# A change to a kernel

A Trainium2 kernel in Tile. Each change is traced through the code before it is run; then its result is given, and at the end why.

## The inputs

From the reference program:

~~~python
D_MODEL = 4096
BATCH = 1
SEQ = 256
DEPTH = 2
N_MEM = 256
REC_WIDTH = 3 * D_MODEL // 4
XA_HEADS = 4
XA_HEAD_DIM = D_MODEL // (4 * XA_HEADS)
XA_WIDTH = XA_HEADS * XA_HEAD_DIM
IN_WIDTH = 2 * REC_WIDTH + 2 * XA_WIDTH
MIX_WIDTH = REC_WIDTH + XA_WIDTH
S5_GROUP = 16
S5_GROUPS = REC_WIDTH // S5_GROUP
S5_STATE = 64
S5_DT_MIN = 1e-3
S5_DT_MAX = 1e-1
LRU_BLOCK = 256
LRU_BLOCKS = REC_WIDTH // LRU_BLOCK
LRU_C = 8.0
CONV_W = 4
N_MIXERS = 2
N_A = (DEPTH + 1) // 2
N_B = DEPTH // 2
EPS = 1e-6
kernel_name = 'hybrid_s5_rglru_memxattn_sandwich'
~~~

The reference program's inputs, by name, type and shape:

~~~text
x: float32 [1, 256, 4096]
mem: float32 [1, 256, 4096]
w_in: float32 [2, 4096, 8192]
w_kv: float32 [2, 4096, 2048]
w_out: float32 [2, 4096, 4096]
pre_norm: float32 [2, 4096]
post_norm: float32 [2, 4096]
mem_norm: float32 [2, 4096]
s5_lam_re: float32 [1, 192, 64]
s5_lam_im: float32 [1, 192, 64]
s5_log_step: float32 [1, 192]
s5_b_re: float32 [1, 192, 64, 16]
s5_b_im: float32 [1, 192, 64, 16]
s5_c_re: float32 [1, 192, 16, 64]
s5_c_im: float32 [1, 192, 16, 64]
s5_d: float32 [1, 3072]
s5_w_glu: float32 [1, 3072, 3072]
s5_b_glu: float32 [1, 3072]
lru_conv_w: float32 [1, 4, 3072]
lru_conv_b: float32 [1, 3072]
lru_w_a: float32 [1, 12, 256, 256]
lru_b_a: float32 [1, 12, 256]
lru_w_x: float32 [1, 12, 256, 256]
lru_b_x: float32 [1, 12, 256]
lru_lam: float32 [1, 3072]
~~~

## The kernel

This version passes the check below. Parts that the changes do not touch are left out, as marked.

~~~python
from collections import deque
from contextlib import ExitStack
import numpy as np
import concourse.bass as bass
import concourse.tile as tile
from concourse import mybir
from concourse._compat import with_exitstack
from concourse.masks import make_identity
F32 = mybir.dt.float32
F32R = mybir.dt.float32r
I32 = mybir.dt.int32
AF = mybir.ActivationFunctionType
ALU = mybir.AluOpType
PSUM = bass.MemoryType.PSUM
DRAM = bass.MemoryType.DRAM
D = 4096
T = 256
E = 3072
XA = 1024
EPS = 1e-6
KD = D // 128
KE = E // 128
KX = XA // 128
NT = 96
BT = 48
TH = T // 2
MAGIC = 12582912.0
SM = {}
# ... lines 29 to 33 left out
SM_W = _o
def size(ap):
    n = 1
    for s in ap.shape[1:]:
        n *= s
    return n
class Trunk:
    def __init__(self, ctx, tc, I, out):
        self.tc, self.nc, self.I, self.out = tc, tc.nc, I, out
# ... lines 43 to 47 left out
        self.step = -6
        self.side = deque()
        self.steps = []
        self.done = set()
        self.fine = False
        self.late = 0
    def _dve(self, c):
        self.dve_t += c
    def tt(self, out, a, b, op):
        self._dve(1.04 * size(out) + 70)
        self.nc.vector.tensor_tensor(out=out, in0=a, in1=b, op=op)
    def add(self, out, a, b):
        self.tt(out, a, b, ALU.add)
    def sub(self, out, a, b):
        self.tt(out, a, b, ALU.subtract)
    def mul(self, out, a, b):
        self.tt(out, a, b, ALU.mult)
    def stt(self, out, a, s, b, op0, op1):
        self._dve(1.04 * size(out) + 130)
        self.nc.vector.scalar_tensor_tensor(out=out, in0=a, scalar=s, in1=b, op0=op0, op1=op1)
    def ts(self, out, a, s1, op0, s2=None, op1=None):
        self._dve(0.55 * size(out) + 70)
        if op1 is None:
            self.nc.vector.tensor_scalar(out=out, in0=a, scalar1=s1, scalar2=None, op0=op0)
        else:
            self.nc.vector.tensor_scalar(out=out, in0=a, scalar1=s1, scalar2=s2, op0=op0, op1=op1)
    def vcopy(self, out, a):
        self._dve(0.7 * size(out) + 70)
        self.nc.vector.tensor_copy(out=out, in_=a)
    def recip(self, out, a):
        self._dve(7 * size(out) + 70)
        self.nc.vector.reciprocal(out=out, in_=a)
    def act(self, out, a, f=AF.Identity, **kw):
        self.act_t += 0.86 * size(out) + 110
        self.nc.scalar.activation(out=out, in_=a, func=f, **kw)
    def acopy(self, out, a):
        self.act_t += 0.86 * size(out) + 110
        self.nc.scalar.copy(out=out, in_=a)
    def mm(self, out, lhsT, rhs, start, stop, cost):
        self.pe_t += cost
        self.nc.tensor.matmul(out, lhsT=lhsT, rhs=rhs, start=start, stop=stop)
    def dma(self, out, in_):
        out, in_ = (a.bitcast(F32) if a.dtype == F32R else a for a in (out, in_))
        self.nc.sync.dma_start(out=out, in_=in_)
    def fill(self):
        if self.pieces:
            self.pieces.popleft()()
    def at(self, k, fn):
        self.due.setdefault(max(k, self.step + self.late), deque()).append(fn)
    def hook(self, i, fn):
        self.hooks.setdefault(i, []).append(fn)
    def setup(self):
        tc, ctx = self.tc, self.ctx
        P = lambda name, bufs, **kw: ctx.enter_context(tc.tile_pool(name=name, bufs=bufs, **kw))
        self.cpool = P("const", 1)
        self.wraw = P("wraw", 3)
# ... lines 104 to 106 left out
        self.ev = P("ev", 3)
        self.stp = P("st", 2)
# ... lines 109 to 111 left out
        self.pm = self.ps_m.tile([128, 2, T], F32, name="pm")
        self.dram = P("dram", 1, space=DRAM)
        dt = lambda n, s, d=F32: self.dram.tile(s, d, name=n, tag=n)
        self.uF = dt("uF", [KE, 128, T])
        self.uHL = dt("uHL", [2, E, T])
        self.gF = dt("gF", [KE, 128, T])
        self.gHL = dt("gHL", [2, KE, 128, T])
        self.sil = dt("sil", [KE, 128, T])
        self.hs = dt("hs", [KE, 128, T])
        self.og = dt("og", [KD, 128, T])
        self.h1 = dt("h1", [KD, 128, T])
        self.qd = [dt(f"qd{i}", [KX, 128, T]) for i in range(2)]
        self.sq = [dt(f"sqd{i}", [KX, 128, T]) for i in range(2)]
        self.kd = [dt(f"kd{i}", [KX, 128, T]) for i in range(2)]
        self.vd = [dt(f"vd{i}", [2, 128, XA]) for i in range(2)]
        c = self.cpool
        self.sm = c.tile([128, SM_W], F32, name="sm")
        self.ones = c.tile([128, 128], F32, name="ones")
        self.ident = c.tile([128, 128], F32, name="ident")
        self.n4sp = c.tile([128, KE], F32, name="n4sp")
        self.acc = c.tile([128, 2, T], F32, name="acc")
        self.rbx = c.tile([128, T], F32, name="rbx")
        self.rbm = c.tile([128, T], F32, name="rbm")
        self.colm = c.tile([128, 2], F32, name="colm")
        self.nc.vector.memset(self.ones, 1.0)
        make_identity(self.nc, self.ident)
    def small(self, name, i, n=1):
        o, w = SM[name]
        return self.sm[:, o + i:o + i + n]
    def acc_square(self, src, first):
        sq = self.stp.tile([128, 2, T], F32, name="sq", tag="sq", bufs=1)
        self.act(sq, src, AF.Square)
        if first:
            self.vcopy(self.acc, sq)
        else:
            self.add(self.acc, self.acc, sq)
    def rstd(self, rb, col, when, then=None):
        nc = self.nc
        st = {}
        def s0():
            ps = self.pm[:, 0, :]
            st["ps"] = ps
            for n in range(2):
                for j in range(2):
                    self.mm(ps[:, n:n + 1], self.acc[:, j, n * 128:n * 128 + 128], self.ones[:, 0:1],
                            j == 0, j == 1, 100)
        def s1():
            v = self.stp.tile([128, 8], F32, name="nv", tag="nv", bufs=2)
            st["v"] = v
            self.ts(v[:, 0:2], st["ps"][:, 0:2], 1.0 / D, ALU.mult, EPS, ALU.add)
            self.act(v[:, 2:4], v[:, 0:2], AF.Sqrt)
            self.act_t += 2700
        def s2():
            v = st["v"]
            self.recip(v[:, 4:6], v[:, 2:4])
            self.mul(v[:, 6:8], v[:, 4:6], v[:, 4:6])
            self.mul(v[:, 6:8], v[:, 6:8], v[:, 0:2])
            self.ts(v[:, 6:8], v[:, 6:8], -0.5, ALU.mult, 1.5, ALU.add)
            self.mul(col, v[:, 4:6], v[:, 6:8])
            dg = self.ev.tile([128, T], F32, name="dg", tag="e1")
            st["dg"] = dg
            for n in range(2):
                self.ts(dg[:, n * 128:n * 128 + 128], self.ident, col[:, n:n + 1], ALU.mult)
        def s3():
            ps = self.pm[:, 0, :]
            st["ps2"] = ps
            for n in range(2):
                self.mm(ps[:, n * 128:n * 128 + 128], self.ones, st["dg"][:, n * 128:n * 128 + 128],
                        True, True, 220)
        def s4():
            self.vcopy(rb, st["ps2"])
            if then is not None:
                then()
        for i, f in zip((1, 2, 3, 5, 6), (s0, s1, s2, s3, s4)):
            self.at(when + i, f)
    def prep(self, src, gain, layer, dst, ks, square=False, last=False, rb=None, col=None):
        st = self.stp.tile([128, 2, T], F32, name="st", tag="st")
        for j, k in enumerate(ks):
            self.dma(st[:, j, :], src[k])
        def go():
            for j, k in enumerate(ks):
                g = self.small(gain, layer * KD + k)
                self.act(dst[:, 0, k, :], st[:, j, :], AF.Identity, scale=g)
                self.stt(dst[:, 1, k, :], st[:, j, :], g, dst[:, 0, k, :].bitcast(F32), ALU.mult, ALU.subtract)
            if square:
                self.acc_square(st, ks[0] == 0)
                if last:
                    self.rstd(rb, col, self.step + 1)
        return go
    def prep_phase(self, start, src, gain, layer, dst, square=False, rb=None, col=None, spacing=1):
        def load(c):
            if c >= KD // 2:
                return
            f = self.prep(src, gain, layer, dst(), (2 * c, 2 * c + 1), square, c == KD // 2 - 1, rb, col)
            def go():
                f()
                load(c + 2)
            self.hook(start + int(c * spacing), go)
        self.hook(start - 3, lambda: load(0))
        self.hook(start - 2, lambda: load(1))
    def add_phase(self, w, nm, ks, operand, evac, mc=4, kc=2, vproj=False, ready=lambda kg: True, m0=0):
        nkg = len(ks) // kc
        for mg in range(nm // mc):
            grp = {}
            for kg in range(nkg):
                self.steps.append(dict(w=w, idx=mg * nkg + kg, mg=mg, kg=kg, nkg=nkg, grp=grp, mc=mc, kc=kc,
                                       ks=ks[kg * kc:kg * kc + kc], operand=operand, evac=evac, v=vproj, m0=m0,
                                       ready=(lambda mg=mg, kg=kg: mg > 0 or ready(kg))))
    def load_w(self, i):
        if not 0 <= i < len(self.steps):
            return
        s = self.steps[i]
        raw = self.wraw.tile([128, 1024], F32, name="raw", tag="raw")
        self.dma(raw, s["w"][s["idx"]])
        s["raw"] = raw
    def split_w(self, i):
        if not 0 <= i < len(self.steps):
            return
        s = self.steps[i]
        raw = s.pop("raw")
        s["hi"], s["lo"] = [], []
        for h in range(2):
            hi = self.whi.tile([128, 512], F32R, name="hi", tag="hi")
            lo = self.wlo.tile([128, 512], F32R, name="lo", tag="lo")
            s["hi"].append(hi)
            s["lo"].append(lo)
            self.acopy(hi, raw[:, h * 512:h * 512 + 512])
            np_ = 2 if self.fine else 1
            for j in range(np_):
                def piece(j=j, h=h, hi=hi, lo=lo, n=512 // np_):
                    c = slice(j * n, j * n + n)
                    r = slice(h * 512 + j * n, h * 512 + j * n + n)
                    self.sub(lo[:, c], raw[:, r], hi[:, c].bitcast(F32))
                self.pieces.append(piece)
    def mm_step(self, i):
        s = self.steps[i]
        if "custom" in s:
            s["custom"](s)
            return
        hi, lo = s["hi"], s["lo"]
        X = s["operand"]()
        grp, mc, kc = s["grp"], s["mc"], s["kc"]
        if s["kg"] == 0:
            if s["v"]:
                grp["acc"] = [self.ps_acc.tile([128, 512], F32, name="acc", tag="acc") for _ in range(2)]
            else:
                grp["acc"] = [self.ps_acc.tile([128, 2, T], F32, name="acc", tag="acc") for _ in range(mc // 2)]
        for kk, k in enumerate(s["ks"]):
            first = s["kg"] == 0 and kk == 0
            last = s["kg"] == s["nkg"] - 1 and kk == kc - 1
            xh, xl = X[:, 0, k, :], X[:, 1, k, :]
            if s["v"]:
                wh, wl = hi[kk], lo[kk]
                for n in range(2):
                    a = grp["acc"][n]
                    r = slice(n * 128, n * 128 + 128)
                    self.mm(a, xh[:, r], wh, first, False, 217)
                    self.mm(a, xl[:, r], wh, False, False, 217)
                    self.mm(a, xh[:, r], wl, False, last, 217)
            else:
                for m in range(mc):
                    a = grp["acc"][m // 2][:, m % 2, :]
                    h, c = (kk * mc + m) // 4, (kk * mc + m) % 4 * 128
                    wh, wl = hi[h][:, c:c + 128], lo[h][:, c:c + 128]
                    self.mm(a, wh, xh, first and m % 2 == 0, False, 109)
                    self.mm(a, wh, xl, False, False, 109)
                    self.mm(a, wl, xh, False, last and m % 2 == 1, 109)
        if s["kg"] == s["nkg"] - 1:
            acc = grp["acc"]
            if s["v"]:
                for n in range(2):
                    self.at(self.step + 1 + (0 if s["m0"] else 2 * n), lambda n=n: s["evac"](s["m0"] + s["mg"], n, acc[n]))
            else:
                for m in range(mc):
                    self.at(self.step + 1 + (max(0, m - 1) if mc != 4 else m), lambda m=m: s["evac"](s["m0"] + s["mg"] * mc + m, acc[m // 2][:, m % 2, :]))
        del s["hi"], s["lo"]
    def run_side(self):
        while self.side and self.dve_t < self.pe_t and self.act_t < self.pe_t:
            self.late = 1
            try:
                if next(self.side[0]) == "wait":
                    return
            except StopIteration:
                self.side.popleft()
            finally:
                self.late = 0
    def run(self):
        n = len(self.steps)
        i = -5
        while i < n or self.due or self.side:
            self.step += 1
            for f in self.hooks.pop(i, ()):
                f()
            q = self.due.pop(self.step, None)
            while q:
                q.popleft()()
                self.fill()
                if not q:
                    q = self.due.pop(self.step, None)
            if not 0 <= i < n or self.steps[i]["ready"]():
                if 0 <= i < n:
                    self.mm_step(i)
                self.split_w(i + 2)
                i += 1
                w = i + 4
            else:
                self.pe_t += 2616
                w = -1
            self.dve_t = max(self.dve_t, self.pe_t - 3000)
            self.act_t = max(self.act_t, self.pe_t - 3000)
            self.run_side()
            while self.pieces:
                self.fill()
            self.load_w(w)
    def e(self, tag, dt=F32):
        return self.ev.tile([128, T], dt, name=tag, tag=tag)
    def ev_u0(self, m, ps):
        u, uh, ul = self.e("e1"), self.e("e2", F32R), self.e("e3", F32R)
        self.mul(u, ps, self.rbx)
        self.acopy(uh, u)
        def b():
            self.sub(ul, u, uh.bitcast(F32))
        def c():
            self.dma(self.uF[m], u)
            self.dma(self.uHL[0, m * 128:m * 128 + 128], uh)
            self.dma(self.uHL[1, m * 128:m * 128 + 128], ul)
            self.done.add(("u", m))
        self.at(self.step + 1, b)
        self.at(self.step + 2, c)
    def ev_silu(self, dst):
        def f(m, ps):
            g, sg, o = self.e("e1"), self.e("e2"), self.e("e3")
            self.mul(g, ps, self.rbx)
            self.act(sg, g, AF.Sigmoid)
            self.at(self.step + 1, lambda: self.mul(o, g, sg))
            self.at(self.step + 2, lambda: self.dma(dst[m], o))
        return f
    def ev_row(self, dst, rb):
        def f(m, ps):
            o = self.e("e1")
            self.mul(o, ps, rb)
            self.at(self.step + 2, lambda: self.dma(dst[m], o))
        return f
    def ev_v(self, dst, tag="sq"):
        def f(half, n, ps):
            o = self.stp.tile([128, 2, T], F32, name=tag, tag=tag, bufs=1 if tag == "sq" else 2).rearrange("p a b -> p (a b)")
            self.act(o, ps, AF.Identity, scale=self.colm[:, n:n + 1])
            self.dma(dst[n, :, half * 512:half * 512 + 512], o)
        return f
    def put_mixed(self, X, k, y):
        self.acopy(X[:, 0, k, :], y)
        self.at(self.step + 1, lambda: self.sub(X[:, 1, k, :], y, X[:, 0, k, :].bitcast(F32)))
    def ev_glu(self, m, ps):
        st = self.stp.tile([128, 2, T], F32, name="st", tag="st")
        self.dma(st[:, 0, :], self.gF[m])
        self.dma(st[:, 1, :], self.sil[m])
        sg, y = self.e("e1"), self.e("e2")
        self.act(sg, ps, AF.Sigmoid, bias=self.small("bglu", m))
        def b():
            self.mul(y, sg, st[:, 0, :])
            self.mul(y, y, st[:, 1, :])
            self.put_mixed(self.B, m, y)
        self.at(self.step + 1, b)
    def ev_out0(self, m, ps):
        o = self.e("e1")
        self.act(o, ps, AF.Identity, scale=self.small("post", m))
        sq = self.e("e2")
        self.act(sq, ps, AF.Square)
        def b():
            if m < 2:
                self.vcopy(self.acc[:, m, :], sq)
            else:
                self.add(self.acc[:, m % 2, :], self.acc[:, m % 2, :], sq)
            if m == KD - 1:
                self.rstd(self.rbx, self.colm2, self.step + 1, then=self.boundary)
                self.boundary_begin()
                self.boundary_load(0)
                self.boundary_load(1)
        self.at(self.step + 1, b)
        self.at(self.step + 2, lambda: self.dma(self.og[m], o))
    def boundary_begin(self):
        self.bdctx = ExitStack()
        self.bd = self.bdctx.enter_context(self.tc.tile_pool(name="bd", bufs=3))
        self.bdl = {}
    def boundary_load(self, c):
        if c >= KD // 2:
            return
        o = self.bd.tile([128, 2, T], F32, name="bo", tag="bo", bufs=2)
        x = self.bd.tile([128, 2, T], F32, name="bx", tag="bx", bufs=2)
        for j in range(2):
            self.dma(o[:, j, :], self.og[2 * c + j])
            self.dma(x[:, j, :], self.I["x"][2 * c + j])
        self.bdl[c] = (o, x)
    def boundary(self):
        self.B = self.big.tile([128, 2, KD, T], F32R, name="Bhn", tag="B")
        rb = self.rbx.unsqueeze(1).to_broadcast([128, 2, T])
        for c in range(KD // 2):
            r = {}
            def f0(c=c, r=r):
                o, x = self.bdl.pop(c)
                h = self.bd.tile([128, 2, T], F32, name="bh", tag="bh", bufs=3)
                r["h"] = h
                self.mul(h, o, rb)
                self.fill()
                self.add(h, h, x)
                self.boundary_load(c + 2)
            def f1(c=c, r=r):
                for j in range(2):
                    k = 2 * c + j
                    self.act(self.B[:, 0, k, :], r["h"][:, j, :], AF.Identity, scale=self.small("pre", KD + k))
                r["sq"] = self.bd.tile([128, 2, T], F32, name="bs", tag="bs", bufs=1)
                self.act(r["sq"], r["h"], AF.Square)
            def f2(c=c, r=r):
                h = r["h"]
                for j in range(2):
                    k = 2 * c + j
                    self.stt(self.B[:, 1, k, :], h[:, j, :], self.small("pre", KD + k),
                             self.B[:, 0, k, :].bitcast(F32), ALU.mult, ALU.subtract)
                if c == 0:
                    self.vcopy(self.acc, r["sq"])
                else:
                    self.add(self.acc, self.acc, r["sq"])
                for j in range(2):
                    self.dma(self.h1[2 * c + j], h[:, j, :])
                if c == KD // 2 - 1:
                    self.rstd(self.rbx2, self.colm2, self.step + 1, then=self.set_rb)
            w = self.step + 1 + 7 * c // 4
            self.at(w, f0)
            self.at(w + 1, f1)
            self.at(w + 2, f2)
    def set_rb(self):
        self.rbx = self.rbx2
        self.bdctx.close()
        self.lru_begin()
    def ev_g1(self, m, ps):
        st = self.stp.tile([128, 2, T], F32, name="st", tag="st")
        self.dma(st[:, 0, :], self.hs[m])
        g, sg = self.e("e1"), self.e("e2")
        self.mul(g, ps, self.rbx)
        self.act(sg, g, AF.Sigmoid)
        def b():
            self.mul(g, g, sg)
            self.mul(g, g, st[:, 0, :])
            self.put_mixed(self.A, m, g)
        self.at(self.step + 1, b)
    def ev_out1(self, m, ps):
        if m == 0:
            self.fin = self.big.tile([128, 2, KD, T], F32, name="Bfin", tag="B")
        o = self.fin[:, 0, m, :]
        self.act(o, ps, AF.Identity, scale=self.small("post", KD + m))
        sq = self.e("e2")
        self.act(sq, ps, AF.Square)
        self.dma(self.fin[:, 1, m, :], self.h1[m])
        def b():
            if m < 2:
                self.vcopy(self.acc[:, m, :], sq)
            else:
                self.add(self.acc[:, m % 2, :], self.acc[:, m % 2, :], sq)
            if m == KD - 1:
                self.rstd(self.rbm, self.colm2, self.step + 1, then=self.final)
        self.at(self.step + 1, b)
    def final(self):
        for c in range(KD // 4):
            k = slice(4 * c, 4 * c + 4)
            rb = self.rbm.unsqueeze(1).to_broadcast([128, 4, T])
            o = self.fin[:, 0, k, :]
            self.mul(o, o, rb)
            self.add(o, o, self.fin[:, 1, k, :])
            self.dma(self.out[k].rearrange("k p t -> p k t"), o)
    def poly(self, p, x, cs):
        self.ts(p, x, cs[0], ALU.mult, cs[1], ALU.add)
        for c in cs[2:]:
            self.mul(p, p, x)
            self.ts(p, p, c, ALU.add)
# ... lines 486 to 560 left out
    def s5(self):
        I, at = self.I, self.at
        es = ExitStack()
        sp = es.enter_context(self.tc.tile_pool(name="s5", bufs=2))
        X0 = self.big.tile([128, 16384], F32, name="Bs5", tag="B")
        XN = BT * 2 * (TH + 1)
        X = X0[:, 0:XN].rearrange("p (n c t) -> p n c t", n=BT, c=2)
        tail = lambda o, n: X0[:, XN + o:XN + o + n]
        cf = sp.tile([128, 7 * NT], F32, name="cf", bufs=1)
        ar, ai, nai, kr, nki, k2r, nk2i = (cf[:, i * NT:(i + 1) * NT] for i in range(7))
        A2 = sp.tile([128, NT, 2, 2], F32, name="A2", bufs=1)
# ... lines 572 to 576 left out
        self.dma(th, I["s5l"][:, 2, :])
        yield "wait"
        yield "wait"
        self.ts(lr, lr, -1e-4, ALU.min)
        yield from self.exp_gen(dt, th, tmp[0:4] + [ki])
# ... lines 582 to 617 left out
        self.mul(t0, ar, ai)
        self.ts(A2[:, :, 0, 1], t0, 2.0, ALU.mult)
        self.ts(A2[:, :, 1, 0], t0, -2.0, ALU.mult)
        self.nc.gpsimd.memset(X[:, :, :, 0:1], 0.0)
        d0s = [sp.tile([128, 128], F32, name=f"d0{i}", tag=f"d0{i}", bufs=1) for i in range(2)]
        for t in d0s:
            self.nc.gpsimd.memset(t, 0.0)
        yield
        st = {}
        def load_h(i):
            if i >= NT // 2 or ("h", i) in st:
                return
            braw = tail(2560 + 512 * (i % 2), 512)
            self.dma(braw, I["s5b"][i])
            stack = sp.tile([128, 2, T], F32R, name="stack", tag="stack")
            src = self.uHL[:, i * 64:i * 64 + 64, :].rearrange("s (j c) t -> s c j t", j=2)
            for s in range(4):
                self.dma(stack[32 * s:32 * s + 32], src[s % 2])
            st["h", i] = [braw, stack, None]
        def split_h(i):
            if i >= NT // 2 or ("h", i) not in st or st["h", i][2] is not None:
                return
            s = st["h", i]
            b = sp.tile([128, 512], F32R, name="bhl", tag="bhl")
            s[2] = b
            self.acopy(b, s[0])
            at(self.step + 1, lambda: self.sub(b[64:128], s[0][64:128], b[64:128].bitcast(F32)))
        def ptmp(n):
            o = 1536 + 512 * (n % 2)
            return (tail(o, 256).rearrange("p (c t) -> p c t", c=2),
                    tail(o + 256, 256).rearrange("p (c t) -> p c t", c=2))
        def x_mm(blk, n):
            i = blk * BT + n
            ps = self.ps_x.tile([128, 2, T], F32, name="psx", tag="x")
            s = st["h", i // 2]
            for c in range(2):
                o = (i % 2) * 256 + c * 128
                self.mm(ps[:, c, :], s[2][:, o:o + 128], s[1][:, i % 2, :], True, True, 109)
            st["x", n] = ps.rearrange("p c (t e) -> p c e t", e=2)
            if i % 2 == 1:
                del st["h", i // 2]
        def x_act(blk, n):
            i = blk * BT + n
            ps = st["x", n]
            p1, p2 = ptmp(n)
            self.act(p1, ps[:, :, 0, :], AF.Identity, scale=ar[:, i:i + 1])
            self.act(p2[:, 0, :], ps[:, 1, 0, :], AF.Identity, scale=nai[:, i:i + 1])
            self.act(p2[:, 1, :], ps[:, 0, 0, :], AF.Identity, scale=ai[:, i:i + 1])
        def x_dve(blk, n):
            ps = st.pop(("x", n))
            p1, p2 = ptmp(n)
            xo = X[:, n, :, 1:]
            self.add(xo, ps[:, :, 1, :], p1)
            self.fill()
            self.add(xo, xo, p2)
        v4 = lambda t: t.rearrange("p (c j m) -> p c j m", c=2, j=4)
        def y_load(ct, part):
            s = st.setdefault(ct, {})
            if part == 0:
                s["craw"] = v4(tail(1536 + 256 * (ct % 2), 256))
                self.dma(s["craw"], I["s5c"][ct])
            elif part == 1:
                s["b2"] = v4(tail(2048 + 256 * (ct % 2), 256))
                self.dma(s["b2"], I["s5b2"][ct])
            else:
                s["u"] = sp.tile([128, T], F32, name="u", tag="u")
                self.dma(s["u"], self.uF[ct])
        def y_coef(ct):
            s = st[ct]
            P = v4(tail(3584, 256))
            Q = v4(sp.tile([128, 256], F32, name="cQ", tag="cQ", bufs=1))
            g = self.nc.gpsimd
            for i, (re, im) in enumerate(((kr, nki), (k2r, nk2i))):
                C = v4(tail(2560 + 512 * (ct % 2) + 256 * i, 256))
# ... lines 692 to 697 left out
        def d0_mm(ct):
            s = st[ct]
            d = self.pm[:, 0, 0:32]
            for k in range(2):
                for j in range(4):
                    self.mm(d[32 * j:32 * j + 32], s["b2"][:, k, j, :], s["C", 0][:, k, j, :], k == 0, k == 1, 66)
        def d0_copy(ct):
            d = d0s[ct % 2]
            for j in range(4):
                r = slice(32 * j, 32 * j + 32)
                self.acopy(d[r, r], self.pm[r, 0, 0:32])
        def y_mm(blk, ct):
            s = st[ct]
            c = ct - blk * (BT // 4)
            ps = self.pm[:, 1, :].rearrange("p (e t) -> p e t", e=2)
            s["y"] = ps
            self.done.add(("ym", ct))
            ue = s["u"].rearrange("p (t e) -> p e t", e=2)[:, 0, :]
            self.mm(ps[:, 0, :], d0s[ct % 2], ue, True, False, 218)
            for e in range(2):
                for k in range(2):
                    for j in range(4):
                        self.mm(ps[32 * j:32 * j + 32, e, :], s["C", 1 - e][:, k, j, :],
                                X[:, c * 4 + j, k, e:e + TH], e == 1 and k == 0, k == 1, 74)
        def y_tasks(blk, ct, S):
            s = st.setdefault(ct, {})
            y = tail(256 * (ct % 4), 256)
            w = tail(1024 + 256 * (ct % 2), 256)
            r = {}
            def f3():
                v = lambda t: t.rearrange("p (t e) -> p e t", e=2)
                self.stt(v(y), v(s["u"]), self.small("d", ct), s["y"], ALU.mult, ALU.add)
            def f4():
                self.act(w, y, AF.Square)
                self.act(w, w, AF.Identity, scale=0.044715, bias=self.ones[:, 0:1])
            def f8():
                r["h"] = sp.tile([128, T], F32R, name="gh", tag="gh", bufs=1)
                self.acopy(r["h"], y)
            def f9():
                gl = sp.tile([128, T], F32R, name="gl", tag="gl", bufs=1)
                self.sub(gl, y, r["h"].bitcast(F32))
                self.dma(self.gF[ct], y)
                self.dma(self.gHL[0, ct], r["h"])
                self.dma(self.gHL[1, ct], gl)
                self.done.add(("g", ct))
                del st[ct]
            at(S - 5, lambda: y_load(ct, 0))
            at(S - 4, lambda: y_load(ct, 1))
            at(S - 2, lambda: y_coef(ct))
            at(S, lambda: y_load(ct, 2))
            at(S, lambda: d0_mm(ct))
            at(S + 1, lambda: d0_copy(ct))
            at(S + 2, lambda: y_mm(blk, ct))
            at(S + 3, f3)
            at(S + 4, f4)
            at(S + 5, lambda: self.mul(w, w, y))
            at(S + 6, lambda: self.act(w, w, AF.Sigmoid, scale=1.5957691216057308))
            at(S + 7, lambda: self.mul(y, y, w))
            at(S + 8, f8)
            at(S + 9, f9)
        for blk in range(NT // BT):
            for n in range(BT + 2):
                i = blk * BT + n
                if n < BT:
                    while ("u", min(blk * (BT // 4) + BT // 4 - 1, (i + 4) // 4)) not in self.done:
                        yield "wait"
                    if ("h", i // 2) not in st:
                        load_h(i // 2)
                        load_h(i // 2 + 1)
                        for _ in range(4):
                            yield "wait"
                    if st["h", i // 2][2] is None:
                        split_h(i // 2)
                        yield "wait"
                        yield "wait"
                if n >= 2:
                    x_dve(blk, n - 2)
                if 1 <= n <= BT:
                    x_act(blk, n - 1)
                if n < BT:
                    x_mm(blk, n)
                    if n % 2 == 1 and n < BT - 4:
                        load_h(i // 2 + 2)
                    if n % 2 == 0 and n < BT - 2:
                        split_h(i // 2 + 1)
                if n % 3 != 2:
                    yield "wait"
                else:
                    yield
            self.done.add(("seq", blk))
            self.fine = True
            c0 = blk * (BT // 4)
            for t in range(1, TH):
                m = sp.tile([128, BT, 2, 2], F32, name="m", tag="m")
                sb = X[:, :, :, t:t + 1].to_broadcast([128, BT, 2, 2])
                self.mul(m, A2[:, blk * BT:blk * BT + BT], sb)
                self.seqfill()
                xt = X[:, :, :, t + 1]
                self.add(xt, xt, m[:, :, 0, :])
                self.seqfill()
                self.add(xt, xt, m[:, :, 1, :])
                self.seqfill()
                yield
            self.fine = False
            self.done.add(("y", blk))
            S = self.step + 6
            for c in range(BT // 4):
                y_tasks(blk, c0 + c, S + 5 * c // 2)
            while ("ym", c0 + BT // 4 - 1) not in self.done:
                yield "wait"
        while ("g", KE - 1) not in self.done:
            yield "wait"
        es.close()
    def seqfill(self):
        if self.pieces:
            self.fill()
        else:
            self._dve(130)
    def attention(self, layer, X):
        es = ExitStack()
        ap = es.enter_context(self.tc.tile_pool(name=f"att{layer}", bufs=2))
        L = {}
        def load(h):
            if h >= 4:
                return
            q = ap.tile([128, 2, T], F32, name="q", tag="q")
            k = ap.tile([128, 2, T], F32, name="k", tag="k")
            v = ap.tile([128, 2, T], F32, name="v", tag="v")
            s = ap.tile([128, 2, T], F32, name="s", tag="s")
            for j in range(2):
                self.dma(q[:, j], self.qd[layer][2 * h + j])
                self.dma(k[:, j], self.kd[layer][2 * h + j])
                self.dma(s[:, j], self.sq[layer][2 * h + j])
                self.dma(v[:, j], self.vd[layer][j, :, h * 256:h * 256 + 256])
            L[h] = (q, k, v, s)
        load(0)
        for _ in range(3):
            yield "wait"
        for h in range(4):
            load(h + 1)
            q, k, v, s = L.pop(h)
            ps = self.ps_x.tile([128, 2, T], F32, name="pss", tag="x")
            for l in range(2):
                for j in range(2):
                    self.mm(ps[:, l, :], q[:, j, l * 128:l * 128 + 128], k[:, j, :], j == 0, j == 1, 432)
            yield "wait"
            p = ap.tile([128, 2, T], F32, name="p", tag="p", bufs=1)
            sc = ap.tile([128, 8], F32, name="sc", tag="sc")
# ... lines 846 to 853 left out
            self.act_t += 2700
            yield "wait"
            self.recip(sc[:, 6:8], sc[:, 4:6])
            for l in range(2):
                self.ts(p[:, l, :], p[:, l, :], sc[:, 6 + l:7 + l], ALU.mult)
            yield "wait"
            yield "wait"
            pT = ap.tile([128, 2, T], F32, name="pT", tag="pT", bufs=1)
            pst = self.ps_x.tile([128, 2, T], F32, name="pst", tag="x")
            for n in range(2):
                for l in range(2):
                    self.pe_t += 214
                    self.nc.tensor.transpose(pst[:, n, l * 128:l * 128 + 128], p[:, l, n * 128:n * 128 + 128],
                                             self.ident)
            yield "wait"
            self.acopy(pT, pst)
            yield "wait"
            yield "wait"
            pso = self.ps_x.tile([128, 2, T], F32, name="pso", tag="x")
            for d in range(2):
                for n in range(2):
                    self.mm(pso[:, d, :], v[:, n, d * 128:d * 128 + 128], pT[:, n, :], n == 0, n == 1, 432)
            yield "wait"
            self.mul(s, s, pso)
            o = X()[:, :, KE + 2 * h:KE + 2 * h + 2, :]
            self.acopy(o[:, 0], s)
            yield "wait"
            self.sub(o[:, 1], s, o[:, 0].bitcast(F32))
            yield
        self.done.add(("att", layer))
        es.close()
    def lru_setup(self):
        lam = self.small("lam", 0, KE)
        lp = self.lp
        s = [lp.tile([128, KE], F32, name=f"ls{i}", tag=f"ls{i}", bufs=1) for i in range(6)]
        ki = lp.tile([128, KE], I32, name="lki", tag="lki", bufs=1)
# ... lines 890 to 907 left out
    def lru_begin(self):
        self.lpctx = ExitStack()
        self.lp = self.lpctx.enter_context(self.tc.tile_pool(name="lru", bufs=2))
        self.side.append(self.lru_setup())
    def lru_block(self, b, G):
        lp, at = self.lp, self.at
        L = self.lru[b] = {}
        cw = lambda t, m: self.small("cw", t * KE + m)
        def load():
            L["u"] = lp.tile([128, 2, T], F32, name="u", tag="u", bufs=1)
            for j in range(2):
                self.dma(L["u"][:, j], self.uF[2 * b + j])
        def c0():
            L["xc"] = lp.tile([128, 2, T], F32, name="xc", tag="xc")
            for j in range(2):
                m = 2 * b + j
                self.act(L["xc"][:, j], L["u"][:, j], AF.Identity, scale=cw(3, m), bias=self.small("cb", m))
        def c1(j):
            xc, u = L["xc"][:, j], L["u"][:, j]
            for s in (1, 2, 3):
                self.stt(xc[:, s:], u[:, :T - s], cw(3 - s, 2 * b + j), xc[:, s:], ALU.mult, ALU.add)
                self.fill()
        def c2():
            L["xhl"] = lp.tile([128, 2, 2, T], F32R, name="xhl", tag="xhl", bufs=1)
            self.acopy(L["xhl"][:, 0], L["xc"])
        def c3():
            self.sub(L["xhl"][:, 1], L["xc"], L["xhl"][:, 0].bitcast(F32))
        def g0(m):
            i = 2 * b + m
            if m == 0:
                L["r"] = lp.tile([128, 2, T], F32, name="r", tag="r", bufs=1)
                L["ig"] = lp.tile([128, 2, T], F32, name="ig", tag="ig", bufs=1)
            r, ig = L["r"][:, m], L["ig"][:, m]
            self.act(r, L["ps"][0][:, m], AF.Sigmoid, bias=self.small("ba", i))
            self.act(ig, L["ps"][1][:, m], AF.Sigmoid, bias=self.small("bx", i))
            self.act(r, r, AF.Tanh, scale=self.n4sp[:, i:i + 1])
        def g1():
            L["q"] = lp.tile([128, 2, T], F32, name="q", tag="q", bufs=1)
            self.ts(L["q"], L["r"], -1.0, ALU.mult, 1.0, ALU.add)
            self.mul(L["xc"], L["ig"], L["xc"])
        def g2():
            self.act(L["ig"], L["r"], AF.Sqrt, scale=-1.0)
            self.act_t += 2700
            self.recip(L["q"][:, 0], L["q"][:, 0])
        def g3():
            self.recip(L["q"][:, 1], L["q"][:, 1])
        def g4():
            L["a"] = lp.tile([128, 2, T], F32, name="a", tag="a", bufs=1)
            self.stt(L["a"], L["r"], 1.0, L["q"], ALU.add, ALU.mult)
            self.fill()
            self.stt(L["ig"], L["q"], 2.0, L["ig"], ALU.mult, ALU.mult)
        def g5():
            self.nc.vector.memset(L["ig"][:, :, 0:1], 1.0)
            self.fill()
            self.mul(L["xc"], L["xc"], L["ig"])
        def g6():
            for m in range(2):
                self._dve(480)
                self.nc.vector.tensor_tensor_scan(out=L["r"][:, m], data0=L["a"][:, m], data1=L["xc"][:, m],
                                                  initial=0.0, op0=ALU.mult, op1=ALU.add)
        def g7():
            for m in range(2):
                self.dma(self.hs[2 * b + m], L["r"][:, m])
            del self.lru[b]
        for k, f in ((-11, load), (-8, c0), (-7, lambda: c1(0)), (-6, lambda: c1(1)), (-5, c2), (-4, c3),
                     ):
            at(G + k, f)
        L["post"] = ((1, lambda: g0(0)), (2, lambda: g0(1)), (3, g1), (4, g2), (5, g3), (6, g4), (7, g5), (8, g6),
                     (9, g7))
    def gate_step(self, s):
        L = self.lru[s["idx"]]
        hi, lo = s["hi"], s["lo"]
        ps = [self.ps_x.tile([128, 2, T], F32, name="psg", tag="x") for _ in range(2)]
# ... lines 981 to 992 left out
        for k, f in L["post"]:
            self.at(self.step + k, f)
    def build(self):
        I, nc = self.I, self.nc
        self.setup()
        c = self.cpool
        self.colm2 = c.tile([128, 2], F32, name="colm2")
        self.rbx2 = c.tile([128, T], F32, name="rbx2")
        self.dma(self.sm, I["small"])
        self.A = self.big.tile([128, 2, KD, T], F32R, name="A", tag="A")
        allk = list(range(KD))
        A, B = (lambda: self.A), (lambda: self.B)
        self.lru = {}
        mark = {}
        self.add_phase(I["w_u0a"], 8, allk, A, self.ev_u0, mc=8, kc=1)
        self.add_phase(I["w_u0b"], 4, allk, A, self.ev_u0, mc=2, kc=4, m0=8)
        self.add_phase(I["w_u0c"], KE - 12, allk, A, self.ev_u0, m0=12)
        self.add_phase(I["w_g0"], KE, allk, A, self.ev_silu(self.sil))
        self.add_phase(I["w_gq0"], KX, allk, A, self.ev_silu(self.sq[0]))
        self.add_phase(I["w_q0"], KX, allk, A, lambda m, ps: self.ev_row(self.qd[0], self.rbx)(m, ps))
        mark["k0"] = len(self.steps)
        self.add_phase(I["w_k0"], KX, allk, A, self.ev_row(self.kd[0], self.rbm))
        self.add_phase(I["w_v0"], KX, allk, A, self.ev_v(self.vd[0]), vproj=True)
        mark["k1"] = len(self.steps)
        self.add_phase(I["w_k1"], KX, allk, A, self.ev_row(self.kd[1], self.rbm))
        self.add_phase(I["w_v1a"], 4, allk, A, self.ev_v(self.vd[1]), vproj=True)
        mark["glu"] = len(self.steps)
        self.add_phase(I["w_glu"], KE, list(range(KE)), A, self.ev_glu,
                       ready=lambda kg: ("gload", 2 * kg + 1) in self.done)
        mark["out0"] = len(self.steps)
        self.add_phase(I["w_out0"], KD, list(range(KE, KD)) + list(range(KE)), B, self.ev_out0,
                       ready=lambda kg: ("att", 0) in self.done)
        mark["v1"] = len(self.steps)
        self.add_phase(I["w_v1b"], 4, allk, A, self.ev_v(self.vd[1], "st"), vproj=True, m0=1)
        mark["u1"] = len(self.steps)
        ev_u1 = lambda m, ps: self.ev_row(self.uF, self.rbx)(m, ps)
        self.add_phase(I["w_u1a"], 8, allk, B, ev_u1, mc=8, kc=1)
        self.add_phase(I["w_u1b"], 4, allk, B, ev_u1, mc=2, kc=4, m0=8)
        self.add_phase(I["w_u1c"], KE - 12, allk, B, ev_u1, m0=12)
        self.add_phase(I["w_gq1"], KX, allk, B, self.ev_silu(self.sq[1]))
        self.add_phase(I["w_q1"], KX, allk, B, lambda m, ps: self.ev_row(self.qd[1], self.rbx)(m, ps))
        mark["gate1"] = len(self.steps)
        self.add_phase(I["w_g1"], KE, allk, B, self.ev_g1)
        gates = [mark["u1"] + 48 + 11 * b for b in range(12)]
        for b in range(12):
            self.steps.insert(gates[b], dict(w=I["w_lru"], idx=b, custom=self.gate_step, ready=lambda: True))
            self.hook(gates[b] - 12, lambda b=b: self.lru_block(b, self.step + 12))
        mark["out1"] = len(self.steps)
        self.add_phase(I["w_out1"], KD, list(range(KE, KD)) + list(range(KE)), A, self.ev_out1,
                       ready=lambda kg: ("att", 1) in self.done)
        self.prep_phase(-2, I["x"], "pre", 0, A, True, self.rbx, self.colm2, spacing=1.5)
        def newA(tag):
            def f():
                self.A_next = self.big.tile([128, 2, KD, T], F32R, name="A" + tag, tag="A")
            return f
        self.prep_phase(mark["k0"] - 14, I["mem"], "memg", 0, A, True, self.rbm, self.colm)
        self.prep_phase(mark["k1"] - 14, I["mem"], "memg", 1, A)
        def load_g(k):
            if ("gload", k) in self.done:
                return
            self.done.add(("gload", k))
            for s in range(2):
                self.dma(self.A[:, s, k, :], self.gHL[s, k])
        def try_g(k):
            if ("gload", k) in self.done:
                return
            if ("g", k) in self.done:
                load_g(k)
            else:
                self.at(self.step + 1, lambda: try_g(k))
        for k in range(KE):
            self.hook(mark["glu"] - 16 + k // 2 + 2, lambda k=k: try_g(k))
        def start_B():
            self.B = self.big.tile([128, 2, KD, T], F32R, name="Bmix", tag="B")
        def att0():
            start_B()
            while ("v", 0) not in self.done:
                yield "wait"
            yield from self.attention(0, B)
        self.side.append(self.s5())
        self.side.append(att0())
        def mem1():
            self.prep_phase(mark["out0"] + 8, I["mem"], "memg", 1, A, spacing=2)
        self.hook(mark["out0"] + 4, mem1)
        self.hook(mark["k1"] + 8, lambda: self.done.add(("v", 0)))
        def att1_begin():
            self.lpctx.close()
            self.side.append(self.attention(1, A))
        self.hook(gates[-1] + 12, att1_begin)
        self.mark = mark
        self.run()
@with_exitstack
def kernel_body(ctx: ExitStack, tc: tile.TileContext, I: dict, out: bass.AP):
    with tc.manual_schedule():
        Trunk(ctx, tc, I, out).build()
def lay(w, mc=4, kc=2):
    K, M = w.shape
    a = w.reshape(K // 128 // kc, kc, 128, M // 128 // mc, mc, 128).transpose(3, 0, 2, 1, 4, 5)
    return np.ascontiguousarray(a).reshape(-1, 128, kc * mc * 128)
def cols(v):
    return np.ascontiguousarray(v.reshape(-1, 128).T)
def layout(i):
    A = {k: np.asarray(v) for k, v in i.items()}
    r = {}
    r["x"] = np.ascontiguousarray(A["x"][0].T).reshape(KD, 128, T)
    r["mem"] = np.ascontiguousarray(A["mem"][0].T).reshape(KD, 128, T)
    for l in range(2):
        w = A["w_in"][l]
        r[f"w_u{l}a"] = lay(w[:, :1024], 8, 1)
        r[f"w_u{l}b"] = lay(w[:, 1024:1536], 2, 4)
        r[f"w_u{l}c"] = lay(w[:, 1536:E])
        r[f"w_g{l}"] = lay(w[:, E:2 * E])
        r[f"w_q{l}"] = lay(w[:, 2 * E:2 * E + XA])
        r[f"w_gq{l}"] = lay(w[:, 2 * E + XA:])
        kv = A["w_kv"][l]
        r[f"w_k{l}"] = lay(kv[:, :XA])
        if l == 0:
            r["w_v0"] = lay(kv[:, XA:])
        else:
            r["w_v1a"] = lay(kv[:, XA:XA + 512])
            r["w_v1b"] = lay(kv[:, XA + 512:])
        o = A["w_out"][l]
        r[f"w_out{l}"] = lay(np.concatenate([o[E:], o[:E]], axis=0))
    r["w_glu"] = lay(A["s5_w_glu"][0])
    ga = np.stack([A["lru_w_a"][0], A["lru_w_x"][0]], axis=1)
    ga = ga.reshape(12, 2, 2, 128, 2, 128).transpose(0, 3, 1, 2, 4, 5)
    r["w_lru"] = np.ascontiguousarray(ga).reshape(12, 128, 1024)
    parts = {"pre": cols(A["pre_norm"]), "post": cols(A["post_norm"]), "memg": cols(A["mem_norm"]),
             "d": cols(A["s5_d"]), "bglu": cols(A["s5_b_glu"]), "cw": cols(A["lru_conv_w"]),
             "cb": cols(A["lru_conv_b"]), "ba": cols(A["lru_b_a"]), "bx": cols(A["lru_b_x"]),
             "lam": cols(A["lru_lam"])}
    r["small"] = np.concatenate([parts[n] for n in SM], axis=1)
    pl = lambda v: v.reshape(NT, 128).T
# ... lines 1126 to 1140 left out
    r["s5c"] = c.reshape(24, 128, 2, 4, 32)
    return r
def build_nc(arrays):
    import concourse.bacc as _bacc
    nc = _bacc.Bacc("TRN2", target_bir_lowering=False, num_devices=1)
    I = {}
    for name, a in arrays.items():
        I[name] = nc.dram_tensor(f"in_{name}", a.shape, mybir.dt.from_np(a.dtype), kind="ExternalInput").ap()
    out = nc.dram_tensor("out_0", (KD, 128, T), F32, kind="ExternalOutput").ap()
    with tile.TileContext(nc) as tc:
        kernel_body(tc, I, out)
    return nc
def kernel(**inputs):
    from concourse.bass_utils import run_bass_kernel_spmd as _run
    arrays = layout(inputs)
    nc = build_nc(arrays)
    r = _run(nc, [{f"in_{k}": v for k, v in arrays.items()}], core_ids=[0])
    o = np.asarray(r.results[0]["out_0"])
    return np.ascontiguousarray(o.reshape(D, T).T).reshape(1, T, D)
~~~

## The check

Each version is built for the chip and then run in the instruction-level simulator with its race detector on. The run must end, and the outputs must be finite and agree with the reference within bounds. A version can fail by a data race, a semaphore race, a deadlock, NaN or inf, wrong values, a read of memory that it has not written, or a refusal by the build. The simulator fills memory that was never written with NaN and refuses most reads of bytes that still belong to an earlier tile. Tile gives a tile its slot at its first write; tiles of one tag take their slots in the order in which the code first writes them, while other ready work may be reordered; a deadlock over slots is found when the kernel is built.

## Change 1, to the kernel above

~~~diff
--- before.py
+++ after.py
@@ -280,7 +280,7 @@
             acc = grp["acc"]
             if s["v"]:
                 for n in range(2):
-                    self.at(self.step + 1 + (0 if s["m0"] else 2 * n), lambda n=n: s["evac"](s["m0"] + s["mg"], n, acc[n]))
+                    self.at(self.step + 1 + 2 * n, lambda n=n: s["evac"](s["m0"] + s["mg"], n, acc[n]))
             else:
                 for m in range(mc):
                     self.at(self.step + 1 + (max(0, m - 1) if mc != 4 else m), lambda m=m: s["evac"](s["m0"] + s["mg"] * mc + m, acc[m // 2][:, m % 2, :]))
@@ -435,7 +435,7 @@
                     self.dma(self.h1[2 * c + j], h[:, j, :])
                 if c == KD // 2 - 1:
                     self.rstd(self.rbx2, self.colm2, self.step + 1, then=self.set_rb)
-            w = self.step + 1 + 7 * c // 4
+            w = self.step + 1 + 2 * c
             self.at(w, f0)
             self.at(w + 1, f1)
             self.at(w + 2, f2)
@@ -627,7 +627,7 @@
         def load_h(i):
             if i >= NT // 2 or ("h", i) in st:
                 return
-            braw = tail(2560 + 512 * (i % 2), 512)
+            braw = self.stp.tile([128, 2, T], F32, name="st", tag="st").rearrange("p a b -> p (a b)")
             self.dma(braw, I["s5b"][i])
             stack = sp.tile([128, 2, T], F32R, name="stack", tag="stack")
             src = self.uHL[:, i * 64:i * 64 + 64, :].rearrange("s (j c) t -> s c j t", j=2)
@@ -643,9 +643,9 @@
             self.acopy(b, s[0])
             at(self.step + 1, lambda: self.sub(b[64:128], s[0][64:128], b[64:128].bitcast(F32)))
         def ptmp(n):
-            o = 1536 + 512 * (n % 2)
-            return (tail(o, 256).rearrange("p (c t) -> p c t", c=2),
-                    tail(o + 256, 256).rearrange("p (c t) -> p c t", c=2))
+            if n == 0:
+                st["pt"] = [self.stp.tile([128, 2, T], F32, name="sq", tag="sq", bufs=1), self.acc]
+            return [st["pt"][n % 2][:, i].rearrange("p (c t) -> p c t", c=2)[:, :, 0:TH] for i in range(2)]
         def x_mm(blk, n):
             i = blk * BT + n
             ps = self.ps_x.tile([128, 2, T], F32, name="psx", tag="x")
@@ -659,13 +659,13 @@
         def x_act(blk, n):
             i = blk * BT + n
             ps = st["x", n]
-            p1, p2 = ptmp(n)
+            p1, p2 = st["p", n] = ptmp(n)
             self.act(p1, ps[:, :, 0, :], AF.Identity, scale=ar[:, i:i + 1])
             self.act(p2[:, 0, :], ps[:, 1, 0, :], AF.Identity, scale=nai[:, i:i + 1])
             self.act(p2[:, 1, :], ps[:, 0, 0, :], AF.Identity, scale=ai[:, i:i + 1])
         def x_dve(blk, n):
             ps = st.pop(("x", n))
-            p1, p2 = ptmp(n)
+            p1, p2 = st.pop(("p", n))
             xo = X[:, n, :, 1:]
             self.add(xo, ps[:, :, 1, :], p1)
             self.fill()
@@ -771,6 +771,8 @@
                         yield "wait"
                         yield "wait"
                 if n >= 2:
+                    while blk > 0 and ("ym", (blk - 1) * (BT // 4) + (n - 2) // 4) not in self.done:
+                        yield "wait"
                     x_dve(blk, n - 2)
                 if 1 <= n <= BT:
                     x_act(blk, n - 1)
@@ -780,7 +782,7 @@
                         load_h(i // 2 + 2)
                     if n % 2 == 0 and n < BT - 2:
                         split_h(i // 2 + 1)
-                if n % 3 != 2:
+                if n % 4 != 3:
                     yield "wait"
                 else:
                     yield
@@ -803,8 +805,6 @@
             S = self.step + 6
             for c in range(BT // 4):
                 y_tasks(blk, c0 + c, S + 5 * c // 2)
-            while ("ym", c0 + BT // 4 - 1) not in self.done:
-                yield "wait"
         while ("g", KE - 1) not in self.done:
             yield "wait"
         es.close()
@@ -1015,7 +1015,6 @@
         self.add_phase(I["w_v0"], KX, allk, A, self.ev_v(self.vd[0]), vproj=True)
         mark["k1"] = len(self.steps)
         self.add_phase(I["w_k1"], KX, allk, A, self.ev_row(self.kd[1], self.rbm))
-        self.add_phase(I["w_v1a"], 4, allk, A, self.ev_v(self.vd[1]), vproj=True)
         mark["glu"] = len(self.steps)
         self.add_phase(I["w_glu"], KE, list(range(KE)), A, self.ev_glu,
                        ready=lambda kg: ("gload", 2 * kg + 1) in self.done)
@@ -1023,12 +1022,14 @@
         self.add_phase(I["w_out0"], KD, list(range(KE, KD)) + list(range(KE)), B, self.ev_out0,
                        ready=lambda kg: ("att", 0) in self.done)
         mark["v1"] = len(self.steps)
-        self.add_phase(I["w_v1b"], 4, allk, A, self.ev_v(self.vd[1], "st"), vproj=True, m0=1)
+        self.add_phase(I["w_v1"], KX, allk, A, self.ev_v(self.vd[1], "st"), vproj=True)
         mark["u1"] = len(self.steps)
-        ev_u1 = lambda m, ps: self.ev_row(self.uF, self.rbx)(m, ps)
-        self.add_phase(I["w_u1a"], 8, allk, B, ev_u1, mc=8, kc=1)
-        self.add_phase(I["w_u1b"], 4, allk, B, ev_u1, mc=2, kc=4, m0=8)
-        self.add_phase(I["w_u1c"], KE - 12, allk, B, ev_u1, m0=12)
+        def ev_u1(m, ps):
+            if self.rbx is self.rbx2:
+                self.ev_row(self.uF, self.rbx)(m, ps)
+            else:
+                self.at(self.step + 1, lambda: ev_u1(m, ps))
+        self.add_phase(I["w_u1"], KE, allk, B, ev_u1)
         self.add_phase(I["w_gq1"], KX, allk, B, self.ev_silu(self.sq[1]))
         self.add_phase(I["w_q1"], KX, allk, B, lambda m, ps: self.ev_row(self.qd[1], self.rbx)(m, ps))
         mark["gate1"] = len(self.steps)
@@ -1098,19 +1099,18 @@
     r["mem"] = np.ascontiguousarray(A["mem"][0].T).reshape(KD, 128, T)
     for l in range(2):
         w = A["w_in"][l]
-        r[f"w_u{l}a"] = lay(w[:, :1024], 8, 1)
-        r[f"w_u{l}b"] = lay(w[:, 1024:1536], 2, 4)
-        r[f"w_u{l}c"] = lay(w[:, 1536:E])
+        if l == 0:
+            r["w_u0a"] = lay(w[:, :1024], 8, 1)
+            r["w_u0b"] = lay(w[:, 1024:1536], 2, 4)
+            r["w_u0c"] = lay(w[:, 1536:E])
+        else:
+            r["w_u1"] = lay(w[:, :E])
         r[f"w_g{l}"] = lay(w[:, E:2 * E])
         r[f"w_q{l}"] = lay(w[:, 2 * E:2 * E + XA])
         r[f"w_gq{l}"] = lay(w[:, 2 * E + XA:])
         kv = A["w_kv"][l]
         r[f"w_k{l}"] = lay(kv[:, :XA])
-        if l == 0:
-            r["w_v0"] = lay(kv[:, XA:])
-        else:
-            r["w_v1a"] = lay(kv[:, XA:XA + 512])
-            r["w_v1b"] = lay(kv[:, XA + 512:])
+        r[f"w_v{l}"] = lay(kv[:, XA:])
         o = A["w_out"][l]
         r[f"w_out{l}"] = lay(np.concatenate([o[E:], o[:E]], axis=0))
     r["w_glu"] = lay(A["s5_w_glu"][0])
~~~

### Trace

1. Hunks in order.
 - `mm_step`: value-projection evacuations always at `step + 1 + 2 * n`; `acc` PSUM tiles.
 - `boundary`: `w` goes from `7 * c // 4` to `2 * c`.
 - `load_h`: `braw` moves from the tail of `X0` to pool `st`, tag `st` (2 slots).
 - `ptmp`: temporaries move from the tail to one `sq` tile (1 slot) and `self.acc`.
 - `x_act`/`x_dve`: pass the APs through `st["p", n]`.
 - x loop: gate on `("ym", ...)` before `x_dve`; one free yield in four; the wait for the last `ym` after each block goes.
 - `build`: `w_v1a` and `w_v1b` become `w_v1` after out0, tag `st`; u1 is one phase; `ev_u1` re-queues itself until `rbx2` is set.
 - `layout`: `w_u1`, `w_v1` replace the split arrays.

2. Names and shapes. `lay(w[:, :E])` gives 6 groups of 16 steps, matching `KE // 4` and `kc=2`. `lay(kv[:, XA:])` gives 2 groups of 16, and `half = m0 + mg` is 0, 1, covering both 512-column halves of `vd[1]`. `I` takes every key of `layout`, so both names exist. Agreed.

3. Step numbers. u0a 32, u0b 16, u0c 48, g0 96, gq0 32, q0 32: `k0` = 256. k0 and v0 have 32 each: `k1` = 320. k1 has 32: `glu` = 352. Out0 begins at 448, `v1` at 576, `u1` at 608. `step` equals `i` until a not-ready stall, and shifts uniformly afterwards.

4. Why the tail had to be left: `y_tasks` of block 0 uses tail 0..1536, craw 1536..2048, b2 2048..2560, C 2560..3584, P 3584..3840. The old `ptmp` (1536..2560) and `braw` (2560..3584) would collide with the now overlapping y work. The new places do not.

5. Can block 1 overwrite X before block 0's `y_mm` reads it? `x_dve(1, n-2)` waits for `("ym", (n-2)//4)`. `y_mm` reads `c * 4 + j`, thus channels 4c..4c+3. For n=2 that is ct 0, for n=5 ct 0, for n=6 ct 1, for n=49 ct 11. `done.add` comes in the same call as the matmuls, so the reads precede the write in code and Tile orders the engines. Column 0 is never rewritten and stays zero. The gate replaces the removed wait.

6. Dictionary `st`: `("h", i)`, `("x", n)`, `("p", n)`, `"pt"` and integer `ct` do not clash. `ptmp(0)` runs in `x_act(blk, 0)` after all `("p", ...)` of the last block were popped. `[:, i]` is [128, 256], rearranged to [128, 2, 128]: `TH` = 128 fits, and ScalarE writes, VectorE reads SBUF. A parity's temporaries, n and n+2: `x_dve(n)` is emitted before `x_act(n+1)`, hence before `x_act(n+2)`.

7. Do `acc`, `sq` and `st` meet another user? The x prep ends at hook -2 + 22 = 20, and its `rstd` reads `acc` near step 22. Block 0's x phase needs `("u", 1)`, done at 34, so its first `x_act` is about step 40. 48 channels at 4 per 3 steps end near 78. The sequence costs about 1000 DVE units per `t` plus the pieces, near 1.6 `t` per step: about 80 steps, ending near 160. Block 1's x phase takes 6 + 38 steps plus gating, ending near 205. The mem prep writes `st` first at hook 239 and squares from 242. The prelude is partly left out, so the margin of about 30 steps is an estimate; the old order had block 1's x phase later still. `ev_v` with `sq` is from 304 on.

8. `braw` in two slots: half j is loaded at n=2j-3 and split at n=2j-2, its `sub` one step later. At n=1 half 2 takes the slot of half 0, whose split came three waits earlier; at n=3 half 3 takes that of half 1, split at n=0. Last load is half 23 at n=43. Even n always waits, so the `sub` precedes `x_mm` at n=2j. Closed.

9. A reuse around glu: `load_g(k)` is hooked at glu-14+k//2; k1's last group reads pair kg at glu-16+kg, two steps earlier. Glu starts 16 steps sooner, but s5 ends near 205+80+40 = 325, and `ready` stalls otherwise. A is prepared again by `mem1` between out0+5 and out0+38 for the whole v1 phase; `colm` still holds the memory's rstd. In v1 no one else uses `st`.

10. Boundary against u1, with step v1 = 0. `ev_out0(31)` at 3, `rstd` stages 6, 7, 8, 10, 11; `boundary` at 11, so f0 at 12+2c, f1 at 13+2c, f2 at 14+2c. u1 step kg reads pair kg at 32+kg. c=0: 14 before 32; c=8: 30 before 40; c=15: 44 before 47. Due work runs before `mm_step`, so every slice is written first.

11. `rbx2`: `rstd` called at 44 has stages 46, 47, 48, 50, 51; `set_rb` at 51. u1 group 0 evacuates at 48, 49, 50, 51. m 0 to 2 defer to 51; due[51] is s4, m3, m2, m1, m0. All read `rbx2` after its `vcopy`. The group's PSUM tiles wait only until 51; the next group's evacuations start at 64. Pool `ps_acc`'s size is left out, but two groups' tiles are also live together in v0.

12. Four `e1` tiles at step 51 against `P("ev", 3)`: the fourth `mul` needs m3's slot, whose `dma` is queued for 53. Is that a cycle? If engine order were frozen as coded, `load_w` of step 51 (raw slot freed by subs behind that `mul`) would stand before that DMA on the sync queue, closing a cycle. Against this, the rule given is that other ready work may be reordered around a write lacking a slot: the subs, the load and the DMA of m3 depend on nothing from the fourth `mul`. `ev_u0` also writes a fourth `e1` (m=3 at 34) ahead of the DMA of m=0, though by less. Data dependencies hold no cycle; this remains the chief doubt.

13. LRU: block b loads `uF` at u1+37+11b; m 0 and 1 are stored at u1+21, m 5 near u1+36 against u1+59. `lru_begin` is at u1+19, before the first gate at u1+48. Ordered.

14. Weighing: X reuse, tail, `acc`, B and A close by emission order. The riskiest new access is the burst of four `e1` writes in `ev_u1`, released by `self.at(self.step + 2, lambda: self.dma(dst[m], o))`, which depends on nothing behind the blocked write. The forecast is a pass, with a slot deadlock as the main alternative.

Verdict before the run: it passes the check (chance of passing: 71 in 100).

### Result

The version deadlocked.

~~~text
DeadlockException: Deadlock detected!
Tile e1_26146 (needed by I-26147, InstTensorTensor from kernel.py::58) is waiting for a slot of tag 'e1' (without tag= or offset=, a tile's tag is its name) of pool 'ev' (bufs=3); all of that tag's slots are held by e1_26140, e1_26142, e1_26144.
Tile raw_26217 (needed by I-26218, InstDMACopy from kernel.py::91) is waiting for a slot of tag 'raw' (without tag= or offset=, a tile's tag is its name) of pool 'wraw' (bufs=3); all of that tag's slots are held by raw_26063, raw_26097, raw_26133.
If the tiles on a line above must be live at the same time, raise bufs= for their tag or give some of them another tag.
  line 1156, in kernel: nc = build_nc(arrays)
  line 1150, in build_nc: with tile.TileContext(nc) as tc:
~~~

## Trying a fix

Step 12 found it: `e1_26140`, `e1_26142` and `e1_26144` fill `ev`, `e1_26146` waits at line 58, and `raw_26217` waits on the full `raw` tag. The re-queue by one step bunches the evacuations. A repair must keep their one-step spacing, which needs no larger pool.

~~~diff
--- before.py
+++ after.py
@@ -1029,5 +1029,5 @@
                 self.ev_row(self.uF, self.rbx)(m, ps)
             else:
-                self.at(self.step + 1, lambda: ev_u1(m, ps))
+                self.at(self.step + 4, lambda: ev_u1(m, ps))
         self.add_phase(I["w_u1"], KE, allk, B, ev_u1)
         self.add_phase(I["w_gq1"], KX, allk, B, self.ev_silu(self.sq[1]))
~~~

With v1 at 0, m3 evacuates at 51 and m0, m1, m2 at 52, 53, 54, each storing two steps later, so at most three `e1` tiles are live in code order. `dg` is last read at 50. Group 0's PSUM tiles are held until 54, before the next evacuations at 64, and block 0 reads `uF` at 69. The remaining risk is a later fault that the deadlock hid, such as a clash over `pm` or `acc` with estimated timing. Chance of passing: 84 in 100.

The patched version passed the check.

The run confirms that the cycle over `e1` and `raw` is gone and that no clash over `pm` or `acc` shows in the simulator; the patched version was not run on a chip. The patch cures the fault for the check and keeps the change; m0, m1 and m2 evacuate one, two and three steps later than step 51. "A repair must keep their one-step spacing" is too strong: enough slots for the burst would also break the cycle.

## Why change 1 failed

Tile may reorder ready work, but the code opens `with tc.manual_schedule():`. That this call keeps each engine in code order is inferred from the two waits named; under it a slot wait also blocks what is coded behind it on its engine. Before the change u1a (`mc=8, kc=1`) first evacuated at v1-relative step 48, one step after the `set_rb` that `7 * c // 4` put at 47.

On a chip. The build stops while the instructions are being ordered, so no program exists and nothing reaches a chip.

The trace in hindsight. Step 12 went wrong. It drew the right cycle, then dropped it: "the subs, the load and the DMA of m3 depend on nothing from the fourth `mul`". It applied the allowance for reordering without testing it against the printed `with tc.manual_schedule():` around `build`, and so counted data dependencies alone.

Its comparison with `ev_u0`, "though by less", also passed over what differs. There the fourth `e1` write, m3 at 34, precedes m0's store within the same step; no `load_w` stands between, and the earlier loads' subs are already emitted, because `while self.pieces: self.fill()` drains them each step. In `ev_u1` two `load_w` calls, those of 51 and 52, stand between write and store.

Step 3 miscounted glu: its 24 K tiles at `kc=2` give 12 steps in each of 6 groups, 72 in all, so out0, v1 and u1 begin at 424, 552 and 584, not 448, 576 and 608. Steps 9 to 13 count from the marks, so this changed nothing there. Step 11's order of due[51] was right. Step 7's pacing stays an estimate. Step 14 inherits the error of step 12.

To carry over. When a change lets deferred evacuations pile into one step of a manually scheduled kernel, count the tiles of each tag written before the last use that frees one, and follow every engine involved in code order for a slot wait that leads back.
